# A change to a kernel

A Trainium2 kernel in Tile for eight cores. Each change is traced through the code before it is run; then its result is given, and at the end why.

## The inputs

From the reference program:

~~~python
D_MODEL = 1024
BATCH = 1
SEQ = 1024
DEPTH = 1
CHUNK = 64
MIX_WIDTH = D_MODEL
POOL_WIDTH = D_MODEL // 2
POOL_GROUPS = 4
POOL_GROUP_DIM = POOL_WIDTH // POOL_GROUPS
POOL_WINDOWS = (2, 4, 8, 16)
GDN_WIDTH = MIX_WIDTH - POOL_WIDTH
GDN_HEADS = 4
GDN_HEAD_DIM = GDN_WIDTH // GDN_HEADS
CONV_WIDTH = 4
D_FF = 4 * D_MODEL
EPS = 1e-6
IN_WIDTH = POOL_WIDTH + 4 * GDN_WIDTH + 2 * GDN_HEADS
kernel_name = "hybrid_pool_gdn_trunk"
_drawn_inputs = setup_float32
def setup_float32(seed: int = 0) -> dict:
    key = jax.random.key(0)
    ks = jax.random.split(key, 16)
    nrm = jax.random.normal
    H, Dh = GDN_HEADS, GDN_HEAD_DIM
    x = nrm(ks[0], (BATCH, SEQ, D_MODEL), jnp.float32)
    norm_mix = 1.0 + 0.02 * nrm(ks[1], (DEPTH, D_MODEL), jnp.float32)
    w_in = nrm(ks[2], (DEPTH, D_MODEL, IN_WIDTH), jnp.float32) * D_MODEL ** -0.5
    conv_w = nrm(ks[3], (DEPTH, CONV_WIDTH, 3 * GDN_WIDTH), jnp.float32) * CONV_WIDTH ** -0.5
    w_pool = nrm(ks[4], (DEPTH, POOL_GROUPS, POOL_GROUP_DIM, POOL_GROUP_DIM), jnp.float32) * POOL_GROUP_DIM ** -0.5
    pool_scale = 1.0 + 0.1 * nrm(ks[5], (DEPTH, POOL_WIDTH), jnp.float32)
    a_log = jnp.log(jax.random.uniform(ks[6], (DEPTH, H), jnp.float32, 1.0, 16.0))
    dt = jnp.exp(jax.random.uniform(ks[7], (DEPTH, H), jnp.float32, math.log(1e-3), math.log(1e-1)))
    dt_bias = dt + jnp.log(-jnp.expm1(-dt))
    gdn_norm = 1.0 + 0.02 * nrm(ks[8], (DEPTH, Dh), jnp.float32)
    w_out = nrm(ks[9], (DEPTH, MIX_WIDTH, D_MODEL), jnp.float32) * MIX_WIDTH ** -0.5
    norm_mlp = 1.0 + 0.02 * nrm(ks[10], (DEPTH, D_MODEL), jnp.float32)
    w_up = nrm(ks[11], (DEPTH, D_MODEL, D_FF), jnp.float32) * D_MODEL ** -0.5
    w_down = nrm(ks[12], (DEPTH, D_FF, D_MODEL), jnp.float32) * D_FF ** -0.5
    norm_final = 1.0 + 0.02 * nrm(ks[13], (D_MODEL,), jnp.float32)
    return {"x": x, "norm_mix": norm_mix, "w_in": w_in, "conv_w": conv_w, "w_pool": w_pool,
            "pool_scale": pool_scale, "a_log": a_log, "dt_bias": dt_bias, "gdn_norm": gdn_norm,
            "w_out": w_out, "norm_mlp": norm_mlp, "w_up": w_up, "w_down": w_down,
            "norm_final": norm_final}
def setup_float32(seed=0):
    import zlib
    import numpy as np
    out = dict(_drawn_inputs(seed))
    spreads = {}
    factors = {'norm_mix': 3.284,
     'gdn_norm': 20.044,
     'norm_mlp': 11.431,
     'norm_final': 20.313,
     'pool_scale': 2.874}
    for name, (base, spread) in spreads.items():
        noise = np.random.default_rng([zlib.crc32(name.encode()), seed]).standard_normal(out[name].shape)
        drawn = base * np.exp(spread * noise) if base else spread * noise
        out[name] = __import__('jax').numpy.asarray(drawn.astype(out[name].dtype))
    for name, factor in factors.items():
        out[name] = (out[name] * factor).astype(out[name].dtype)
    return out
def setup_inputs():
    return {k: jnp.asarray(v).astype(jnp.bfloat16) for k, v in setup_float32(0).items()}
~~~

## The kernel

This version passes the check below.

~~~python
import numpy as np
import ml_dtypes
import concourse.bass as bass
from concourse import mybir
F = mybir.ActivationFunctionType
A = mybir.AluOpType
BF = mybir.dt.bfloat16
F32 = mybir.dt.float32
G8 = [list(range(8))]
EPS = 1e-6
def input_shard_spec():
    ax = ("core_a", "core_b", "hbm")
    return {"w_up": (None, None, ax), "w_down": (None, ax, None), "norm_final": (ax,)}
def _tables():
    n = np.arange(128)
    part, free = n[:, None], n[None, :]
    ident = (part == free).astype(np.float32)
    neg = np.where(free > part, 0.0, -1e30).astype(np.float32)
    m0t = -((free > part) & (free // 8 == part // 8)).astype(np.float32)
    m0 = -((part > free) & (free // 8 == part // 8)).astype(np.float32)
    m1 = -((part > free) & (free // 32 == part // 32) & (free // 8 != part // 8)).astype(np.float32)
    m2 = -((part > free) & (free // 32 != part // 32)).astype(np.float32)
    table = np.stack([ident, neg, m0t, m0, m1, m2], axis=1).astype(ml_dtypes.bfloat16)
    upper = (part <= free).astype(np.float32)
    core = np.ones((8, 65), np.float32)
    core[0, 0] = 0.0
    for c in range(8):
        for g, w in enumerate((2, 4, 8, 16)):
            core[c, 1 + 16 * g:17 + 16 * g] = 1.0 / np.minimum(c * 128 + np.arange(16) + 1, w)
    return table, upper, core
def kernel(tc, ins, outs):
    nc = tc.nc
    table_np, upper_np, core_np = _tables()
    d_table = nc.inline_tensor(table_np, name="c_table")
    d_upper = nc.inline_tensor(upper_np, name="c_upper")
    d_core = nc.inline_tensor(core_np, name="c_core")
    x = ins["x"][0]
    w_in = ins["w_in"][0].rearrange("(k p) n -> p k n", p=128)
    nc.allow_non_contiguous_dma(reason="small parameter loads").__enter__()
    ET = mybir.EngineType
    pid = nc.sync.partition_id()
    nc.scalar.preload_act_table_set("natural_log_exp_and_others")
    with tc.sbuf_pool(name="sb", bufs=1) as sb, tc.psum_pool(name="ps", bufs=3) as ps:
        with tc.manual_schedule(engines={ET.PE, ET.SP, ET.Activation, ET.DVE}):
            share = {}
            for tag, bufs, names in (
                ("f2", 4, "k_ex v_ex q_ex zex rk ro junkh hT sqh hb"),
                ("b1", 6, "k_cv k_sg v_cv v_sg q_cv q_sg zc zs rkb og rob"),
                ("prj", 2, "k_pr v_pr q_pr"),
                ("wkat", 1, "wk aT"),
                ("dg", 3, "dg4 dg8 dg0"),
                ("u2t", 4, "u2_0 u2_1 u2_2 u2_3"),
            ):
                for nm_ in names.split():
                    share[nm_] = (tag, bufs)
            def T(shape, dt, name, tag=None, bufs=1):
                tag, bufs = share.get(name, (tag or name, bufs))
                return sb.tile(shape, dt, name=name, tag=tag, bufs=bufs)
            def P(tag, dt=F32):
                return ps.tile([128, 512] if dt == F32 else [128, 1024], dt, tag=tag, name="ps_" + tag, bufs=4 if tag == "l" else 2)
            tab = T([128, 6, 128], BF, "tab")
            nc.scalar.dma_start(out=tab[:], in_=d_table[:, :, :])
            ident = tab[:, 0, :]
            rows = T([56, 128], BF, "rows")
            rows2 = T([16, 128], BF, "rows2")
            nc.scalar.dma_start(out=rows[8:56, :], in_=ins["conv_w"][0].rearrange("j (t p) -> (j t) p", p=128))
            nc.scalar.dma_start(out=rows[0:8, :], in_=ins["norm_mix"][0].rearrange("(k p) -> k p", p=128))
            x_sb = T([128, 1024], BF, "x_sb")
            xh = T([16, 1024], BF, "xh")
            core = T([128, 65], F32, "core")
            nc.sync.dma_start(out=x_sb[:], in_=x[bass.ds(pid * 128, 128), :])
            nc.sync.dma_start(out=xh[:], in_=x[bass.ds(((pid + 7) % 8) * 128 + 112, 16), :])
            w_ab = T([128, 8, 8], BF, "w_ab")
            nc.sync.dma_start(out=w_ab[:], in_=w_in[:, :, 2560:2568])
            wk = T([128, 8, 512], BF, "wk")
            nc.sync.dma_start(out=wk[:, :, 0:256], in_=w_in[:, :, 1024:1280])
            nc.sync.dma_start(out=core[:], in_=d_core[bass.ds(pid, 1), :].to_broadcast([128, 65]))
            nc.sync.dma_start(out=wk[:, :, 256:512], in_=w_in[:, :, 1280:1536])
            al = T([128, 4], BF, "al")
            dtb = T([128, 4], BF, "dtb")
            nc.sync.dma_start(out=al[:], in_=ins["a_log"][:, :].to_broadcast([128, 4]))
            nc.sync.dma_start(out=dtb[:], in_=ins["dt_bias"][:, :].to_broadcast([128, 4]))
            upper = T([128, 128], F32, "upper")
            nc.sync.dma_start(out=upper[:], in_=d_upper[:, :])
            nc.sync.dma_start(out=rows2[0:4, :], in_=ins["pool_scale"][0].rearrange("(g p) -> g p", p=128))
            nc.sync.dma_start(out=rows2[4:5, :], in_=ins["gdn_norm"][:, :])
            nc.sync.dma_start(out=rows2[5:13, :], in_=ins["norm_mlp"][0].rearrange("(k p) -> k p", p=128))
            wv = T([128, 8, 512], BF, "wv")
            nc.sync.dma_start(out=wv[:], in_=w_in[:, :, 1536:2048])
            wq = T([128, 8, 512], BF, "wq")
            nc.sync.dma_start(out=wq[:], in_=w_in[:, :, 512:1024])
            wp = T([128, 8, 512], BF, "wp")
            nc.sync.dma_start(out=wp[:], in_=w_in[:, :, 0:512])
            wpool = T([128, 4, 128], BF, "wpool")
            nc.sync.dma_start(out=wpool[:], in_=ins["w_pool"][0].rearrange("g c d -> c g d"))
            wz = T([128, 8, 512], BF, "wz")
            nc.sync.dma_start(out=wz[:], in_=w_in[:, :, 2048:2560])
            wo = T([128, 8, 1024], BF, "wo")
            nc.sync.dma_start(out=wo[:], in_=ins["w_out"][0].rearrange("(k p) n -> p k n", p=128))
            wup = T([128, 8, 512], BF, "wup")
            nc.sync.dma_start(out=wup[:], in_=ins["w_up"][0].rearrange("(k p) n -> p k n", p=128))
            wdn = T([128, 4, 1024], BF, "wdn")
            nc.sync.dma_start(out=wdn[:], in_=ins["w_down"][0].rearrange("(k p) n -> p k n", p=128))
            wfb = T([128, 128], BF, "wfb")
            nc.sync.dma_start(out=wfb[:], in_=ins["norm_final"][:].unsqueeze(0).to_broadcast([128, 128]))
            ones_bf = T([128, 512], BF, "ones_bf")
            nc.gpsimd.memset(ones_bf[:], 1.0)
            ones = ones_bf[:, 0:128]
            epsb = T([128, 1], F32, "epsb")
            nc.gpsimd.memset(epsb[:], EPS)
            ones_f = T([128, 128], F32, "ones_f")
            nc.gpsimd.memset(ones_f[:], 1.0)
            mean_bf = T([128, 128], BF, "mean_bf")
            nc.gpsimd.memset(mean_bf[:], 1.0 / 128)
            epsq = T([128, 1], F32, "epsq")
            nc.gpsimd.memset(epsq[:], EPS * EPS * 128)
            Sall = T([128, 8, 64], BF, "Sall")
            nc.gpsimd.memset(Sall[:, 0, :], 0.0)
            def act(out, in_, func, **kw):
                return nc.scalar.activation(out=out, in_=in_, func=func, **kw)
            def stt(out, in0, scalar, in1, op0, op1, **kw):
                return nc.vector.scalar_tensor_tensor(out=out, in0=in0, scalar=scalar, in1=in1, op0=op0, op1=op1, **kw)
            def tt(out, in0, in1, op, eng=None):
                return (eng or nc.vector).tensor_tensor(out=out, in0=in0, in1=in1, op=op)
            def ts(out, in0, s1, s2, op0, op1=None, eng=None):
                kw = {} if op1 is None else {"op1": op1}
                return (eng or nc.vector).tensor_scalar(out=out, in0=in0, scalar1=s1, scalar2=s2, op0=op0, **kw)
            def cp(out, in_, dve):
                return nc.vector.tensor_copy(out=out, in_=in_) if dve else act(out, in_, F.Copy)
            mm = nc.tensor.matmul
            def tr(out, in_, idn):
                return nc.tensor.transpose(out=out, in_=in_, identity=idn)
            warm = P("l")
            def warm_up(n):
                for i in range(n):
                    mm(warm[:], lhsT=ones, rhs=ones_bf[:], start=True, stop=True)
            warm_up(3)
            par = T([128, 72], F32, "par")
            pp = P("g", BF)
            tr(pp[:, 0:56], rows[0:56, :], tab[0:56, 0, 0:56])
            nc.vector.tensor_copy(out=par[:, 0:56], in_=pp[:, 0:56])
            warm_up(5)
            def build_diag(t0, eng, lo=0, hi=16, d=None):
                d = d or T([128, 16, 128], BF, f"dg{t0}")
                for i in range(lo, hi):
                    j, h = divmod(i, 4)
                    c = 8 + j * 12 + t0 + h
                    ts(d[:, i, :], ident, par[:, c:c + 1], None, A.mult, eng=eng)
                return d
            dgk = build_diag(4, nc.vector, 0, 3)
            def build_diag_pool(t0):
                d = T([128, 16, 128], BF, f"dg{t0}")
                cols = par[:, 8:56].rearrange("p (j t) -> p j t", j=4)[:, :, t0:t0 + 4]
                for j in range(4):
                    tt(d[:, 4 * j:4 * j + 4, :], ident.unsqueeze(1).to_broadcast([128, 4, 128]), cols[:, j, :].unsqueeze(2).to_broadcast([128, 4, 128]), A.mult, eng=nc.gpsimd)
                return d
            dgv = build_diag_pool(8)
            dgq = build_diag_pool(0)
            ss = T([128, 4], F32, "ss")
            junk = T([128, 1024], BF, "junk")
            junkh = T([128, 1024], BF, "junkh")
            act(junk[:, 0:512], x_sb[:, 0:512], F.Square, accum_out=ss[:, 0:1])
            stt(junkh[:, 0:512], x_sb[:, 512:1024], 1.0, x_sb[:, 512:1024], A.mult, A.mult, accum_out=ss[:, 1:2])
            r = T([128, 4], F32, "r")
            tt(r[:, 0:1], ss[:, 0:1], ss[:, 1:2], A.add)
            act(r[:, 1:2], r[:, 0:1], F.Ln, scale=1.0 / 1024, bias=epsb[:])
            act(r[:, 2:3], r[:, 1:2], F.Exp, scale=-0.5)
            act(junk[0:16, 512:1024], xh[:, 0:512], F.Square, accum_out=ss[0:16, 2:3])
            stt(junkh[0:16, 512:1024], xh[:, 512:1024], 1.0, xh[:, 512:1024], A.mult, A.mult, accum_out=ss[0:16, 3:4])
            dr = T([128, 128], BF, "dr")
            ts(dr[:], ident, r[:, 2:3], None, A.mult)
            rh = T([16, 4], F32, "rh")
            tt(rh[:, 0:1], ss[0:16, 2:3], ss[0:16, 3:4], A.add)
            act(rh[:, 1:2], rh[:, 0:1], F.Ln, scale=1.0 / 1024, bias=epsb[0:16, :])
            act(rh[:, 2:3], rh[:, 1:2], F.Exp, scale=-0.5)
            drh = T([16, 16], BF, "drh")
            ts(drh[:], tab[0:16, 0, 0:16], rh[:, 2:3], core[0:16, 0:1], A.mult, A.mult)
            uT = T([128, 8, 144], BF, "uT")
            pA, pB, pH = P("g"), P("g"), P("l")
            for k in range(8):
                mm((pA if k < 4 else pB)[:, (k % 4) * 128:(k % 4) * 128 + 128], lhsT=x_sb[:, k * 128:(k + 1) * 128], rhs=dr[:], start=True, stop=True)
            warm_up(3)
            for k in range(8):
                mm(pH[:, k * 16:k * 16 + 16], lhsT=xh[:, k * 128:(k + 1) * 128], rhs=drh[:], start=True, stop=True)
            v4 = lambda p: p[:].rearrange("p (h t) -> p h t", h=4)
            tt(uT[:, 0:4, 16:144], v4(pA), par[:, 0:4].unsqueeze(2).to_broadcast([128, 4, 128]), A.mult)
            for k in range(4, 8):
                act(uT[:, k, 16:144], pB[:, (k % 4) * 128:(k % 4) * 128 + 128], F.Copy, scale=par[:, k:k + 1])
            tt(uT[:, :, 0:16], pH[:, 0:128].rearrange("p (k t) -> p k t", k=8), par[:, 0:8].unsqueeze(2).to_broadcast([128, 8, 16]), A.mult)
            warm_up(2)
        with tc.manual_schedule(engines={ET.PE, ET.SP}):
            def proj_mm(w, dst, h, lo=0, hi=8, off=0):
                for k in range(lo, hi):
                    mm(dst, lhsT=w[:, k, h * 128:(h + 1) * 128], rhs=uT[:, k, off:144], start=(k == 0), stop=(k == 7))
            def proj_gen(w, pr, dves):
                for hp in range(2):
                    p = P("g")
                    pv = p[:, 0:288].rearrange("p (h t) -> p h t", h=2)
                    for hh in range(2):
                        for q in range(2):
                            proj_mm(w, pv[:, hh, :], hp * 2 + hh, 4 * q, 4 * q + 4)
                            yield
                    cp(pr[:, 2 * hp:2 * hp + 2, :], pv, dves[hp])
            def conv_gen(dg, pr, cv, out, ex, sg, order=(0, 1)):
                for hp in order:
                    pc = P("g")
                    for hh in range(2):
                        h = hp * 2 + hh
                        for j in range(4):
                            mm(pc[:, hh * 128:(hh + 1) * 128], lhsT=dg[:, 4 * j + h, :], rhs=pr[:, h, 13 + j:141 + j], start=(j == 0), stop=(j == 3))
                        yield
                    sl = slice(hp * 256, hp * 256 + 256)
                    ts(cv[:, sl], pc[:, 0:256], -40.0, None, A.max)
                    act(ex[:, sl], cv[:, sl], F.Exp, scale=-1.0)
                    act(ex[:, sl], ex[:, sl], F.Ln, bias=1.0)
                    act(sg[:, sl], ex[:, sl], F.Exp, scale=-1.0)
                    tt(out[:, 2 * hp:2 * hp + 2, :].rearrange("p h t -> p (h t)"), cv[:, sl], sg[:, sl], A.mult)
            def tiles(nm):
                return (T([128, 4, 144], BF, nm + "_pr"), T([128, 512], BF, nm + "_cv"), T([128, 4, 128], BF, nm + "_T"), T([128, 512], F32, nm + "_ex"), T([128, 512], BF, nm + "_sg"))
            def run(gen, n=10 ** 6):
                for _ in range(n):
                    try:
                        next(gen)
                    except StopIteration:
                        return False
                return True
            pab = P("l")
            for k in range(8):
                mm(pab[:, 0:8], lhsT=uT[:, k, 16:144], rhs=w_ab[:, k, :], start=(k == 0), stop=(k == 7))
            expA = T([128, 4], F32, "expA")
            arg = T([128, 8], F32, "arg")
            t_a = T([128, 4], F32, "t_a")
            g = T([128, 4], F32, "g")
            sqb = T([128, 4], F32, "sqb")
            act(expA[:], al[:], F.Exp)
            tt(t_a[:], pab[:, 0:4], dtb[:], A.add)
            ts(arg[:, 4:8], pab[:, 4:8], -1.0, 40.0, A.mult, A.min)
            stt(arg[:, 0:4], t_a[:], -1.0, t_a[:], A.mult, A.min)
            act(arg[:], arg[:], F.Exp)
            act(arg[:], arg[:], F.Ln, bias=1.0)
            act(sqb[:], arg[:, 4:8], F.Exp, scale=-1.0)
            stt(g[:], t_a[:], 0.0, arg[:, 0:4], A.max, A.add)
            stt(g[:], g[:], -1.0, expA[:], A.mult, A.mult)
            ug = T([128, 4, 128], F32, "ug")
            dsb = T([128, 4, 128], BF, "dsb")
            for h in range(4):
                ts(ug[:, h, :], upper[:], g[:, h:h + 1], None, A.mult)
            tt(dsb[:], ident.unsqueeze(1).to_broadcast([128, 4, 128]), sqb[:].unsqueeze(2).to_broadcast([128, 4, 128]), A.mult, eng=nc.gpsimd)
            degl = T([128, 4, 128], BF, "degl")
            k_pr, k_cv, kT, k_ex, k_sg = tiles("k")
            gk = proj_gen(wk, k_pr, (True, False))
            run(gk, 4)
            build_diag(4, nc.vector, 3, 10, dgk)
            run(gk)
            build_diag(4, nc.vector, 10, 16, dgk)
            v_pr, v_cv, vT, v_ex, v_sg = tiles("v")
            gvp = proj_gen(wv, v_pr, (False, False))
            gck = conv_gen(dgk, k_pr, k_cv, kT, k_ex, k_sg)
            run(gck, 2)
            pgc = P("l")
            mm(pgc[:, 0:4], lhsT=upper[:], rhs=g[:], start=True, stop=True)
            gc = T([128, 4], F32, "gc")
            ngc = T([128, 4], F32, "ngc")
            run(gck, 2)
            run(gck)
            pg = P("l")
            pgv = pg[:].rearrange("p (h i) -> p h i", h=4)
            mm(pg[:], lhsT=ones_f[:], rhs=ug[:].rearrange("p h i -> p (h i)"), start=True, stop=True)
            run(gvp, 1)
            run(gvp, 2)
            kh = T([128, 4, 128], BF, "kh")
            sqk = T([128, 512], BF, "sqk")
            rk = T([128, 512], F32, "rk")
            rkb = T([128, 512], BF, "rkb")
            pns = [None, None]
            def k_norm_a(hp):
                sl = slice(hp * 256, hp * 256 + 256)
                kv = kT[:, 2 * hp:2 * hp + 2, :].rearrange("p h t -> p (h t)")
                tt(sqk[:, sl], kv, kv, A.mult)
                pns[hp] = P("l")
                mm(pns[hp][:, 0:256], lhsT=ones, rhs=sqk[:, sl], start=True, stop=True)
            def k_norm_b(hp):
                sl = slice(hp * 256, hp * 256 + 256)
                kv = kT[:, 2 * hp:2 * hp + 2, :].rearrange("p h t -> p (h t)")
                act(rk[:, sl], pns[hp][:, 0:256], F.Ln, bias=epsb[:])
                act(rkb[:, sl], rk[:, sl], F.Exp, scale=-0.5)
                tt(kh[:, 2 * hp:2 * hp + 2, :].rearrange("p h t -> p (h t)"), kv, rkb[:, sl], A.mult)
            EG = T([128, 512], BF, "EG")
            gl = T([128, 4], F32, "gl")
            egl = T([128, 4], F32, "egl")
            kds = T([128, 4], F32, "kds")
            nsbeg = T([128, 4], F32, "nsbeg")
            Dst = T([128, 4, 128], BF, "Dst")
            DT = T([128, 4, 128], BF, "DT")
            nc.vector.tensor_copy(out=gc[:], in_=pgc[:, 0:4])
            ts(ngc[:], pgc[:, 0:4], -1.0, None, A.mult)
            nc.vector.tensor_copy(out=gl[:], in_=pgv[:, :, 127])
            mm(pg[:], lhsT=ident, rhs=tab[:, 1, :].unsqueeze(1).to_broadcast([128, 4, 128]), start=False, stop=True, skip_group_check=True)
            for h in range(4):
                act(Dst[:, h, :], pgv[:, h, :], F.Exp, bias=ngc[:, h:h + 1])
            k_norm_a(0)
            psb = P("l")
            mm(psb[:], lhsT=ones, rhs=dsb[:].rearrange("p h i -> p (h i)"), start=True, stop=True)
            tt(DT[:], psb[:].rearrange("p (h i) -> p h i", h=4), Dst[:], A.mult)
            run(gvp, 2)
            def mask(i):
                return tab[:, 1 + i, :].unsqueeze(1).to_broadcast([128, 4, 128])
            k_norm_a(1)
            D0T = T([128, 4, 128], BF, "D0T")
            tt(D0T[:], DT[:], mask(1), A.mult)
            pdt = P("l", BF)
            for h in range(4):
                tr(pdt[:, h * 128:(h + 1) * 128], DT[:, h, :], ident)
            Dn = T([128, 4, 128], BF, "Dn")
            nc.vector.tensor_copy(out=Dn[:].rearrange("p h i -> p (h i)"), in_=pdt[:, 0:512])
            D0 = T([128, 4, 128], BF, "D0")
            tt(D0[:], Dn[:], mask(2), A.mult)
            D1 = T([128, 4, 128], BF, "D1")
            tt(D1[:], Dn[:], mask(3), A.mult, eng=nc.gpsimd)
            D2 = T([128, 4, 128], BF, "D2")
            tt(D2[:], Dn[:], mask(4), A.mult, eng=nc.gpsimd)
            for hp in range(2):
                k_norm_b(hp)
                run(gvp, 1)
            tt(kds[:], gl[:], gc[:], A.subtract)
            act(egl[:], gl[:], F.Exp)
            act(kds[:], kds[:], F.Exp)
            act(nsbeg[:], gc[:], F.Exp)
            stt(nsbeg[:], nsbeg[:], -1.0, sqb[:], A.mult, A.mult)
            L0T = T([128, 4, 128], BF, "L0T")
            L0 = T([128, 4, 128], BF, "L0")
            L0I = T([128, 4, 128], BF, "L0I")
            KK = T([128, 4, 128], BF, "KK")
            L1 = T([128, 4, 128], BF, "L1")
            L2 = T([128, 4, 128], BF, "L2")
            pks = []
            for hp in range(2):
                pk = P("l")
                pks.append(pk[:, 0:256].rearrange("p (h t) -> p h t", h=2))
                for hh in range(2):
                    mm(pks[hp][:, hh, :], lhsT=kh[:, 2 * hp + hh, :], rhs=kh[:, 2 * hp + hh, :], start=True, stop=True)
            idb2 = ident.unsqueeze(1).to_broadcast([128, 2, 128])
            for hp in range(2):
                hs = slice(2 * hp, 2 * hp + 2)
                cp(KK[:, hs, :], pks[hp], hp == 1)
                tt(L0T[:, hs, :], KK[:, hs, :], D0T[:, hs, :], A.mult)
                tt(L0[:, hs, :], KK[:, hs, :], D0[:, hs, :], A.mult)
            for hp in range(2):
                hs = slice(2 * hp, 2 * hp + 2)
                tt(L0I[:, hs, :], L0[:, hs, :], idb2, A.add)
                tt(L1[:, hs, :], KK[:, hs, :], D1[:, hs, :], A.mult, eng=nc.gpsimd)
            for h in range(4):
                ts(degl[:, h, :], ident, egl[:, h:h + 1], None, A.mult, eng=nc.gpsimd)
            for hp in range(2):
                hs = slice(2 * hp, 2 * hp + 2)
                tt(L2[:, hs, :], KK[:, hs, :], D2[:, hs, :], A.mult, eng=nc.gpsimd)
            Dinc = T([128, 4, 128], BF, "Dinc")
            tt(Dinc[:], Dst[:], ident.unsqueeze(1).to_broadcast([128, 4, 128]), A.add, eng=nc.gpsimd)
            run(gvp)
            rhs = T([128, 4, 256], BF, "rhs")
            kd = T([128, 4, 128], BF, "kd")
            ktok = T([128, 4, 128], BF, "ktok")
            def ktok_gen():
                pkt = P("g", BF)
                for h in range(4):
                    tr(pkt[:, h * 128:(h + 1) * 128], kh[:, h, :], ident)
                yield
                act(ktok[:].rearrange("p h t -> p (h t)"), pkt[:, 0:512], F.Copy)
                tt(rhs[:, :, 128:256], ktok[:], nsbeg[:].unsqueeze(2).to_broadcast([128, 4, 128]), A.mult, eng=nc.gpsimd)
                tt(kd[:], ktok[:], kds[:].unsqueeze(2).to_broadcast([128, 4, 128]), A.mult, eng=nc.gpsimd)
                yield
            def vtok_gen():
                pvt = P("g", BF)
                for h in range(4):
                    tr(pvt[:, h * 128:(h + 1) * 128], vT[:, h, :], ident)
                yield
                for h in range(4):
                    act(rhs[:, h, 0:128], pvt[:, h * 128:(h + 1) * 128], F.Copy, scale=sqb[:, h:h + 1])
                    if h % 2:
                        yield
            q_pr, q_cv, qT, q_ex, q_sg = tiles("q")
            ppr = T([128, 4, 144], F32, "ppr")
            pso = [T([128, 4, 144], F32, f"pso{i}") for i in range(2)]
            inv = T([128, 4, 128], F32, "inv")
            pl = T([128, 4, 128], BF, "pl")
            for gi, w in enumerate((2, 4, 8, 16)):
                nc.gpsimd.memset(inv[:, gi, 16:128], 1.0 / w)
            nc.gpsimd.tensor_copy(out=inv[:, :, 0:16], in_=core[:, 1:65].rearrange("p (g t) -> p g t", g=4))
            def pool_sums():
                prev = ppr
                for i, d in enumerate((1, 2, 4, 8)):
                    nx = pso[i % 2]
                    lo = 2 * d - 1
                    tt(nx[:, i:4, lo:144], prev[:, i:4, lo:144], prev[:, i:4, lo - d:144 - d], A.add, eng=nc.gpsimd)
                    tt(inv[:, i, :], nx[:, i, 16:144], inv[:, i, :], A.mult, eng=nc.gpsimd)
                    prev = nx
                tt(pl[:], inv[:], ppr[:, :, 16:144], A.subtract, eng=nc.gpsimd)
            def fill_gen():
                yield from ktok_gen()
                pg2 = P("g")
                mm(pg2[:], lhsT=ones_f[:], rhs=ug[:].rearrange("p h i -> p (h i)"), start=True, stop=True)
                act(EG[:], pg2[:], F.Exp)
                yield
                yield from conv_gen(dgv, v_pr, v_cv, vT, v_ex, v_sg)
                gp = proj_gen(wp, ppr, (False, False))
                for _ in range(6):
                    next(gp)
                    yield
                yield from vtok_gen()
                yield from gp
                pool_sums()
                yield from proj_gen(wq, q_pr, (False, False))
            fills = fill_gen()
            def link(hp, lv, prods, names, adds):
                pts = [P("l") for _ in prods]
                for n, prod in enumerate(prods):
                    for hh in range(2):
                        o = pts[n][:, hh * 128:hh * 128 + 128]
                        terms = prod(hh)
                        for i, (a, b) in enumerate(terms):
                            mm(o, lhsT=a, rhs=b, start=(i == 0), stop=(i == len(terms) - 1))
                outs_ = []
                for n, nm in enumerate(names):
                    t = T([128, 2, 128], BF, f"{nm}_{lv}_{hp}", tag=f"lk{hp}{n}" if lv < 8 else None, bufs=3 if lv < 8 else 1)
                    src_ = pts[n][:, 0:256].rearrange("p (h i) -> p h i", h=2)
                    if adds[n] is None:
                        cp(t[:], src_, (n == 0) if len(names) == 2 else (hp == 0))
                    else:
                        tt(t[:], src_, adds[n], A.add)
                    outs_.append(t)
                return outs_
            I = ident
            cur, TT_ = [None, None], [None, None]
            c0, c1 = [None, None], [None, None]
            for hp in range(2):
                a = lambda hh, t, hp=hp: t[:, 2 * hp + hh, :]
                c0[hp] = link(hp, 0, [lambda hh: [(a(hh, L0T), a(hh, L0))], lambda hh: [(a(hh, L0), a(hh, L0T))]], ["A2", "A2T"], [None, None])
                run(fills, 1)
            for hp in range(2):
                a = lambda hh, t, hp=hp: t[:, 2 * hp + hh, :]
                b2, b2t = c0[hp]
                c1[hp] = link(hp, 1, [lambda hh: [(b2t[:, hh, :], a(hh, L0I))], lambda hh: [(b2[:, hh, :], b2t[:, hh, :]), (I, I)]], ["X", "A4T"], [L0I[:, 2 * hp:2 * hp + 2, :], None])
                run(fills, 1)
            for hp in range(2):
                X, a4t = c1[hp]
                cur[hp] = link(hp, 2, [lambda hh: [(a4t[:, hh, :], X[:, hh, :])], lambda hh: [(X[:, hh, :], a4t[:, hh, :])]], ["T", "TT"], [None, None])
                run(fills, 1)
            for lv, L in ((3, L1), (6, L2)):
                NN, QX = [None, None], [None, None]
                for hp in range(2):
                    t_, tt_ = cur[hp]
                    NN[hp] = link(hp, lv, [lambda hh: [(tt_[:, hh, :], L[:, 2 * hp + hh, :])], lambda hh: [(L[:, 2 * hp + hh, :], tt_[:, hh, :])]], ["N", "NT"], [None, None])
                    run(fills, 1)
                for hp in range(2):
                    t_, tt_ = cur[hp]
                    n_, nt_ = NN[hp]
                    QX[hp] = link(hp, lv + 1, [lambda hh: [(nt_[:, hh, :], t_[:, hh, :])], lambda hh: [(n_[:, hh, :], nt_[:, hh, :]), (I, I)]], ["X", "Q2"], [t_[:], None])
                    run(fills, 1)
                for hp in range(2):
                    x_, q_ = QX[hp]
                    if lv == 6:
                        (TT_[hp],) = link(hp, 8, [lambda hh: [(x_[:, hh, :], q_[:, hh, :])]], ["TT"], [None])
                    else:
                        cur[hp] = link(hp, lv + 2, [lambda hh: [(q_[:, hh, :], x_[:, hh, :])], lambda hh: [(x_[:, hh, :], q_[:, hh, :])]], ["T", "TT"], [None, None])
                    run(fills, 1)
            VK = T([128, 4, 256], BF, "VK")
            for h in range(4):
                p = P("l")
                mm(p[:, 0:256], lhsT=TT_[h // 2][:, h % 2, :], rhs=rhs[:, h, :], start=True, stop=True)
                cp(VK[:, h, :], p[:, 0:256], h % 2 == 0)
            src = T([128, 8, 192], BF, "src")
            srcv = src[:].rearrange("p (h c) f -> p h c f", c=2)
            for hp in range(2):
                p, pb = P("l"), P("l")
                for hh in range(2):
                    h = 2 * hp + hh
                    mm(p[:, hh * 128:hh * 128 + 128], lhsT=ident, rhs=degl[:, h, :], start=True, stop=False)
                    mm(p[:, hh * 128:hh * 128 + 128], lhsT=VK[:, h, 128:256], rhs=kd[:, h, :], start=False, stop=True)
                for hh in range(2):
                    h = 2 * hp + hh
                    mm(pb[:, hh * 128:hh * 128 + 128], lhsT=kd[:, h, :], rhs=VK[:, h, 0:128], start=True, stop=True)
                hs = slice(2 * hp, 2 * hp + 2)
                nc.vector.tensor_copy(out=srcv[:, hs, 0, 0:128], in_=p[:, 0:256].rearrange("p (h f) -> p h f", h=2))
                act(srcv[:, hs, :, 128:192], pb[:, 0:256].rearrange("p (h c f) -> p h c f", h=2, c=2), F.Copy)
                nc.vector.tensor_copy(out=srcv[:, hs, 1, 0:128], in_=srcv[:, hs, 0, 0:128])
            dst = T([128, 8, 192], BF, "dst")
            with tc.collective(replica_groups=G8, shared_outs=[dst[:]], sems=1) as cc:
                inc = cc.remote_dma_broadcast_einops(dst[:], src[:], remote_sem=cc.sems[0], rearrange="R p S f -> S p R f")
                cc.wait_inc(cc.sems[0], inc, acquire=[dst[:]])
            mixT = T([128, 8, 128], BF, "mixT")
            sqq = T([128, 512], BF, "sqq")
            qd = T([128, 512], BF, "qd")
            aiT = T([128, 4, 128], BF, "aiT")
            QE = T([128, 512], BF, "QE")
            zc, zex = T([128, 512], BF, "zc"), T([128, 512], F32, "zex")
            zs, zg = T([128, 512], BF, "zs"), T([128, 512], BF, "zg")
            ph = [P("h"), P("h")]
            def hblk(c):
                return ph[c // 4][:, (c % 4) * 128:(c % 4) * 128 + 128]
            def proj_z(h):
                proj_mm(wz, pz[:, h * 128:(h + 1) * 128], h, 0, 8, 16)
            run(fills)
            pq = P("l", BF)
            tr(pq[:, 0:13], rows2[0:13, :], tab[0:13, 0, 0:13])
        with tc.manual_schedule(engines={ET.PE, ET.SP, ET.DVE}):
            qTf = qT[:].rearrange("p h t -> p (h t)")
            def step(c):
                p = P("l")
                mm(p[:, 0:64], lhsT=ident, rhs=dst[:, c, 128:192], start=True, stop=False)
                mm(p[:, 0:64], lhsT=dst[:, c, 0:128], rhs=Sall[:, c, :], start=False, stop=True)
                nc.vector.tensor_copy(out=Sall[:, c + 1, :], in_=p[:, 0:64])
            def conv_mm(hp):
                pc = P("g")
                for hh in range(2):
                    h = hp * 2 + hh
                    for j in range(4):
                        mm(pc[:, hh * 128:(hh + 1) * 128], lhsT=dgq[:, 4 * j + h, :], rhs=q_pr[:, h, 13 + j:141 + j], start=(j == 0), stop=(j == 3))
                sl = slice(hp * 256, hp * 256 + 256)
                ts(q_cv[:, sl], pc[:, 0:256], -40.0, None, A.max)
                act(q_ex[:, sl], q_cv[:, sl], F.Exp, scale=-1.0)
                act(q_ex[:, sl], q_ex[:, sl], F.Ln, bias=1.0)
                act(q_sg[:, sl], q_ex[:, sl], F.Exp, scale=-1.0)
            def q_mul(hp):
                sl = slice(hp * 256, hp * 256 + 256)
                tt(qTf[:, sl], q_cv[:, sl], q_sg[:, sl], A.mult)
            def z_exp(hp):
                sl = slice(hp * 256, hp * 256 + 256)
                ts(zc[:, sl], pz[:, sl], -40.0, None, A.max)
                act(zex[:, sl], zc[:, sl], F.Exp, scale=-1.0)
                act(zex[:, sl], zex[:, sl], F.Ln, bias=1.0)
                act(zs[:, sl], zex[:, sl], F.Exp, scale=-1.0)
            nc.vector.tensor_copy(out=par[:, 56:69], in_=pq[:, 0:13])
            nc.vector.tensor_copy(out=Sall[:, 1, :], in_=dst[:, 0, 128:192])
            step(1)
            conv_mm(0)
            step(2)
            conv_mm(1)
            step(3)
            pz = P("g")
            proj_z(0)
            step(4)
            proj_z(1)
            q_mul(0)
            step(5)
            for c in range(4):
                mm(hblk(c), lhsT=x_sb[:, c * 128:(c + 1) * 128], rhs=ident, start=(c % 4 == 0), stop=False, skip_group_check=True)
            q_mul(1)
            step(6)
            Sin = T([128, 8, 64], BF, "Sin")
            with tc.collective(replica_groups=G8, shared_outs=[Sin[:]], sems=1) as cc:
                inc = cc.remote_dma_broadcast_einops(Sin[:], Sall[:], remote_sem=cc.sems[0], rearrange="R p S f -> S p R f")
                cc.wait_inc(cc.sems[0], inc, acquire=[Sin[:]])
            pqk = P("g")
            for h in range(4):
                mm(pqk[:, h * 128:(h + 1) * 128], lhsT=kh[:, h, :], rhs=qT[:, h, :], start=True, stop=True)
            tt(qd[:], qTf, EG[:], A.mult)
            act(sqq[:], qTf, F.Square, scale=float((EPS * 128) ** 0.5))
            tt(aiT[:].rearrange("p h t -> p (h t)"), pqk[:], Dinc[:].rearrange("p h t -> p (h t)"), A.mult)
            proj_z(2)
            proj_z(3)
            pqe = P("l")
            for h in range(4):
                sl = slice(h * 128, h * 128 + 128)
                mm(pqe[:, sl], lhsT=ident, rhs=qd[:, sl], start=True, stop=False)
                mm(pqe[:, sl], lhsT=VK[:, h, 128:256], rhs=aiT[:, h, :], start=False, stop=True)
            z_exp(0)
            z_exp(1)
            nc.vector.tensor_copy(out=QE[:], in_=pqe[:])
            po = [P("l"), P("l")]
            for h in range(4):
                mm(po[h // 2][:, (h % 2) * 128:(h % 2) * 128 + 128], lhsT=VK[:, h, 0:128], rhs=aiT[:, h, :], start=(h % 2 == 0), stop=False, skip_group_check=True)
            for c in range(4, 8):
                mm(hblk(c), lhsT=x_sb[:, c * 128:(c + 1) * 128], rhs=ident, start=(c % 4 == 0), stop=False, skip_group_check=True)
            for hp in range(2):
                for hh in range(2):
                    h = 2 * hp + hh
                    mm(po[hp][:, hh * 128:hh * 128 + 128], lhsT=Sin[:, 2 * h:2 * h + 2, :], rhs=QE[:, h * 128:h * 128 + 128], start=False, stop=True, skip_group_check=True)
            pu = P("g")
            for gi in range(4):
                mm(pu[:, gi * 128:gi * 128 + 128], lhsT=wpool[:, gi, :], rhs=pl[:, gi, :], start=True, stop=True)
            sqo = T([128, 512], BF, "sqo")
            og = T([128, 512], BF, "og")
            ro = T([128, 512], F32, "ro")
            rob = T([128, 512], BF, "rob")
            pno = [None, None]
            for hp in range(2):
                sl = slice(hp * 256, hp * 256 + 256)
                act(sqo[:, sl], po[hp][:, 0:256], F.Square)
            tt(mixT[:, 0:4, :], pu[:].rearrange("p (h t) -> p h t", h=4), par[:, 56:60].unsqueeze(2).to_broadcast([128, 4, 128]), A.mult)
            for hp in range(2):
                sl = slice(hp * 256, hp * 256 + 256)
                stt(zg[:, sl], zc[:, sl], par[:, 60:61], zs[:, sl], A.mult, A.mult)
            def wo_part(ks, last):
                for c in range(8):
                    for k in ks:
                        mm(hblk(c), lhsT=wo[:, k, c * 128:(c + 1) * 128], rhs=mixT[:, k, :], start=False, stop=(last and k == ks[-1]), skip_group_check=True)
            for hp in range(2):
                sl = slice(hp * 256, hp * 256 + 256)
                pno[hp] = P("g")
                mm(pno[hp][:, 0:256], lhsT=ones, rhs=sqq[:, sl], start=True, stop=False)
                mm(pno[hp][:, 0:256], lhsT=mean_bf[:], rhs=sqo[:, sl], start=False, stop=True)
                act(ro[:, sl], pno[hp][:, 0:256], F.Ln, bias=epsq[:])
                act(rob[:, sl], ro[:, sl], F.Exp, scale=-0.5)
                tt(og[:, sl], po[hp][:, 0:256], zg[:, sl], A.mult)
            wo_part((0, 1, 2, 3), False)
            for hp in range(2):
                sl = slice(hp * 256, hp * 256 + 256)
                tt(mixT[:, 4 + 2 * hp:6 + 2 * hp, :].rearrange("p h t -> p (h t)"), og[:, sl], rob[:, sl], A.mult)
                wo_part((4 + 2 * hp, 5 + 2 * hp), hp == 1)
            u2 = [T([128, 8, 32], BF, f"u2_{j}") for j in range(4)]
            ua = [T([128, 8, 8, 32], BF, f"ua_{j}") for j in range(4)]
            hT = T([128, 8, 128], BF, "hT")
            sqh = T([128, 8, 128], BF, "sqh")
            for j in range(4):
                for b in range(2):
                    tt(u2[j][:, 4 * b:4 * b + 4, :], v4(ph[b])[:, :, 32 * j:32 * j + 32], par[:, 61 + 4 * b:65 + 4 * b].unsqueeze(2).to_broadcast([128, 4, 32]), A.mult)
            for b in range(2):
                act(hT[:, 4 * b:4 * b + 4, :], v4(ph[b]), F.Copy)
                act(sqh[:, 4 * b:4 * b + 4, :], hT[:, 4 * b:4 * b + 4, :], F.Square)
            with tc.collective(replica_groups=G8, shared_outs=[t[:] for t in ua], sems=4, stream="up") as cc:
                incs = [cc.remote_dma_broadcast_einops(ua[j][:], u2[j][:], remote_sem=cc.sems[j], repeat="R p k t -> S p R k t") for j in range(4)]
                for j in range(4):
                    cc.wait_inc(cc.sems[j], incs[j], acquire=[ua[j][:]])
            def aux():
                pt = P("l", BF)
                for k in range(8):
                    tr(pt[:, k * 128:(k + 1) * 128], hT[:, k, :], ident)
                hb = T([128, 1024], BF, "hb")
                nc.vector.tensor_copy(out=hb[:], in_=pt[:])
                pss = P("l")
                for k in range(8):
                    mm(pss[:, 0:1], lhsT=sqh[:, k, :], rhs=ones_bf[:, 0:1], start=(k == 0), stop=(k == 7))
                r2 = T([128, 1], F32, "r2")
                act(r2[:], pss[:, 0:1], F.Ln, scale=1.0 / 1024, bias=epsb[:])
                act(r2[:], r2[:], F.Exp, scale=-1.0)
                hc = T([128, 8, 128], BF, "hc")
                r2a = T([128, 8, 1], F32, "r2a")
                with tc.collective(replica_groups=G8, shared_outs=[hc[:], r2a[:]], sems=2, stream="aux") as cc:
                    i0 = cc.remote_dma_broadcast_einops(hc[:], hb[:].rearrange("p (s c) -> p s c", s=8), remote_sem=cc.sems[0], rearrange="R p S c -> S p R c")
                    i1 = cc.remote_dma_broadcast_einops(r2a[:], r2[:], remote_sem=cc.sems[1], repeat="R p f -> S p R f")
                    cc.wait_inc(cc.sems[0], i0, acquire=[hc[:]])
                    cc.wait_inc(cc.sems[1], i1, acquire=[r2a[:]])
                return hc, r2a
            aT = T([128, 4, 8, 128], BF, "aT")
            def up(j, fp):
                p = P("g")
                for ff in range(2):
                    f = fp * 2 + ff
                    for k in range(8):
                        mm(p[:, ff * 256:ff * 256 + 256], lhsT=wup[:, k, f * 128:(f + 1) * 128], rhs=ua[j][:, :, k, :], start=(k == 0), stop=(k == 7))
                rl = sb.tile([128, 2, 8, 32], BF, name="rl", bufs=2)
                act(rl[:].rearrange("p f r t -> p (f r t)"), p[:], F.Relu)
                tt(aT[:, fp * 2:fp * 2 + 2, :, 32 * j:32 * j + 32], rl[:], rl[:], A.mult)
            up(0, 0)
            hc, r2a = aux()
            for j in range(4):
                for fp in range(2):
                    if (j, fp) != (0, 0):
                        up(j, fp)
            out = outs[0][0]
            rcv = [T([128, 4, 8, 128], BF, "rcv0", tag="wv"), T([128, 4, 8, 128], BF, "rcv1", tag="wq")]
            ga = [T([128, 4, 8, 65], F32, "ga0", tag="wp"), T([128, 4, 8, 65], F32, "ga1", tag="wz")]
        with tc.manual_schedule(engines={ET.PE, ET.SP, ET.Activation, ET.DVE}), tc.collective(replica_groups=G8, shared_outs=[t[:] for t in rcv + ga], sems=16, stream="tail") as cc:
            fins = [None] * 8
            rfs = [None] * 8
            def down(R):
                part = sb.tile([128, 1024], BF, name="part", tag="dg", bufs=3)
                for n in range(2):
                    sl = slice(n * 512, n * 512 + 512)
                    p = P("l")
                    for k in range(4):
                        mm(p[:], lhsT=aT[:, k, R, :], rhs=wdn[:, k, sl], start=(k == 0), stop=(k == 3))
                    cp(part[:, sl], p[:], R == 7 and n == 1)
                dst_ = rcv[R // 4][:, R % 4]
                inc = cc.remote_dma_broadcast_einops(dst_, part[:].rearrange("p (s c) -> p s c", s=8), remote_sem=cc.sems[2 * R], rearrange="R p S c -> S p R c")
                cc.wait_inc(cc.sems[2 * R], inc, acquire=[dst_])
            def gather(R, between):
                q = rcv[R // 4][:, R % 4]
                a4 = sb.tile([128, 4, 128], BF, name="a4", bufs=2)
                a2 = sb.tile([128, 2, 128], BF, name="a2", bufs=2)
                a1 = sb.tile([128, 128], BF, name="a1", bufs=2)
                y = sb.tile([128, 128], F32, name="y", bufs=2)
                msg = sb.tile([128, 65], F32, name="msg", bufs=3)
                tt(a4[:], q[:, 0:4, :], q[:, 4:8, :], A.add)
                between()
                tt(a2[:], a4[:, 0:2, :], a4[:, 2:4, :], A.add)
                tt(a1[:], a2[:, 0, :], a2[:, 1, :], A.add)
                stt(y[:], a1[:], r2a[:, R, :], hc[:, R, :], A.mult, A.add)
                act(junk[:, 0:128], y[:], F.Square, accum_out=msg[:, 64:65])
                tt(msg[:, 0:64].bitcast(BF), y[:], wfb[:], A.mult)
                dst_ = ga[R // 4][:, R % 4]
                inc = cc.remote_dma_broadcast_einops(dst_, msg[:], remote_sem=cc.sems[2 * R + 1], repeat="R p f -> S p R f")
                cc.wait_inc(cc.sems[2 * R + 1], inc, acquire=[dst_])
            def final_a(R):
                q = ga[R // 4][:, R % 4]
                rf = rfs[R] = sb.tile([128, 1], F32, name="rf", bufs=3)
                nc.vector.tensor_reduce(out=rf[:], in_=q[:, :, 64], axis=mybir.AxisListType.X, op=A.add)
                act(rf[:], rf[:], F.Ln, scale=1.0 / 1024, bias=epsb[:])
                act(rf[:], rf[:], F.Exp, scale=-0.5)
            def final_b(R):
                if R < 0:
                    return
                q = ga[R // 4][:, R % 4]
                fin = sb.tile([128, 8, 128], BF, name="fin", tag="f2", bufs=4)
                ts(fin[:], q[:, :, 0:64].bitcast(BF), rfs[R][:], None, A.mult)
                nc.sync.dma_start(out=out[R * 128:(R + 1) * 128, :], in_=fin[:].rearrange("p s c -> p (s c)"))
            for i in range(9):
                if i < 8:
                    down(i)
                if i >= 1:
                    gather(i - 1, lambda: final_b(i - 3))
                if i >= 2:
                    final_a(i - 2)
            final_b(6)
            final_a(7)
            final_b(7)
~~~

## The check

Each version is built for the chip and then run in the instruction-level simulator with its race detector on. The run must end, and the outputs must be finite and agree with the reference within bounds. A version can fail by a data race, a semaphore race, a deadlock, NaN or inf, wrong values, a read of memory that it has not written, or a refusal by the build. The simulator fills memory that was never written with NaN and refuses most reads of bytes that still belong to an earlier tile. Tile gives a tile its slot at its first write; tiles of one tag take their slots in the order in which the code first writes them, while other ready work may be reordered; a deadlock over slots is found when the kernel is built.

## Change 1, to the kernel above

~~~diff
--- before.py
+++ after.py
@@ -408,7 +408,6 @@
                     yield
                 yield from vtok_gen()
                 yield from gp
-                pool_sums()
                 yield from proj_gen(wq, q_pr, (False, False))
             fills = fill_gen()
             def link(hp, lv, prods, names, adds):
@@ -500,6 +499,7 @@
             def proj_z(h):
                 proj_mm(wz, pz[:, h * 128:(h + 1) * 128], h, 0, 8, 16)
             run(fills)
+            pool_sums()
             pq = P("l", BF)
             tr(pq[:, 0:13], rows2[0:13, :], tab[0:13, 0, 0:13])
         with tc.manual_schedule(engines={ET.PE, ET.SP, ET.DVE}):
~~~

### Trace

1. The diff, hunk by hunk.
 - Hunk 1 deletes `pool_sums()` from `fill_gen`, between `yield from gp` and `yield from proj_gen(wq, q_pr, (False, False))`.
 - Hunk 2 adds the same call after `run(fills)`, before `pq = P("l", BF)`, still inside the `{ET.PE, ET.SP}` block.
 - Touched buffers are `ppr`, `pso0`, `pso1`, `inv` and `pl`, all in SBUF. No PSUM tile, explicit semaphore or shape changes.

2. Instructions moved. Each of four trips traces two GpSimd `tensor_tensor` operations, and one subtraction follows, so nine instructions move together. All operands are SBUF tiles. The Trainium skill's PSUM page forbids GpSimd any PSUM operand; here `ppr` is an SBUF tile from `T([128, 4, 144], F32, "ppr")`, so the placement is legal.

3. Does the call still occur exactly once, after the data exists?
 - `run(fills)` loops up to 10**6 `next` calls until StopIteration, so `fill_gen` is exhausted.
 - `gp` yields 2 pairs x 2 heads x 2 halves = 8 times. Six are taken in the explicit loop, and `yield from gp` takes the rest.
 - Its last action is `cp(pr[:, 2 * hp:2 * hp + 2, :], pv, dves[hp])` for hp=1. Both copies into `ppr`, heads 0:2 and 2:4, are traced before the new call. Tile therefore sees them as earlier writes and orders the reads.

4. Unwritten reads within the sums, by hand.
 - i=0, d=1, lo=1: writes `pso0[:, 0:4, 1:144]`, reads `ppr` 1:144 and 0:143, which are fully written.
 - i=1, d=2, lo=3: writes `pso1[:, 1:4, 3:144]`, reads `pso0` 3:144 and 1:142, inside 1:144.
 - i=2, d=4, lo=7: writes `pso0[:, 2:4, 7:144]`, reads `pso1` from 3 on.
 - i=3, d=8, lo=15: writes `pso1[:, 3:4, 15:144]`, reads `pso0` from 7 to 136 and from 15, groups 3:4.
 - Each `inv` product reads columns 16:144, 128 wide, above every lo. The arithmetic is unchanged.

5. Is `inv` ready? The four `nc.gpsimd.memset(inv[:, gi, 16:128], 1.0 / w)` cover 16:128, and `tensor_copy` from `core[:, 1:65]` covers 0:16. Both lie before `fill_gen` is even defined. No line between rebinds `inv`, `ppr`, `pso` or `pl`; the closure reaches the same tiles.

6. Could first-write order within a tag now change? `pso0`, `pso1` and `pl` are first written later than before. None of these names, nor `ppr` or `inv`, occurs in `share`, so each has its own tag with bufs=1 and one tile. No other tile waits for their slots. The `lk` tags and the "f2", "b1" and "prj" tags see the same sequence as before.

7. Could PSUM rotation change? `pool_sums` allocates nothing with `P`. The order of "g" tiles, ending with the two for `wq`, is the same, and `ph` and `pq` follow as before. Closed.

8. Is the only consumer still after the producer? `mm(pu[:, gi * 128:gi * 128 + 128], lhsT=wpool[:, gi, :], rhs=pl[:, gi, :], ...)` stands in the next block, after the `Sin` collective. `pl` is written by the final subtraction at the new place, so the read is tracked as a RAW edge.

9. Could the new place after the `dst` collective form a cycle? The engine that the collective uses is not printed.
 - Suppose the sums stand behind a send and wait there. The `src` send depends on `VK`, `degl` and `kd`, none on `pl`, and peers send without needing `pl` either.
 - Suppose they precede the `Sin` send. They need only `ppr`, `inv` and `core`, all produced earlier from local work. PE issues the projection matmuls for `ppr` before any matmul that reads `dst`.
 - PE waits on `pl` only at `pu`, after the `Sin` matmuls; nothing that `pool_sums` reads comes after that. No edge runs back.

10. Neighbours on GpSimd. The sums read across partitions in no step: every operand covers the same 128 partitions, so the page's warning about one core reading another core's partitions does not bite, and Tile orders the chain. Sharing the port pair with VectorE can at most mean blocking, a matter of time only.

11. Weighing. The riskiest new access is the later read of `ppr` and write of `pl` around the collective. It closes with `run(fills)` ahead of the call and the `pu` matmul well behind it. The remaining doubt is the collective's unseen engine use. The forecast is a pass, with the same values.

Verdict before the run: it passes the check (chance of passing: 93 in 100).

### Result

The version passed the check.

## Why change 1 passed

A near version read memory that it had not written, or went out of bounds:

~~~text
concourse.bass_interp.WorkerFailure: Worker process crashed during simulation: 1 (exit code 1), 2 (exit code 1), 3 (exit code 1), 4 (exit code 1), 5 (exit code 1), 6 (exit code 1), 7 (exit code 1), 8 (exit code 1)
Worker 1 raised RuntimeError: Attempt to read data for sbuf tensor ppr_493 (id: 95) accessed memory that's partially uninitialized
(The other workers' errors are in this exception's `raised`, and on stderr.)
~~~

From that version to this one:

~~~diff
--- before.py
+++ after.py
@@ -487,5 +487,4 @@
                 inc = cc.remote_dma_broadcast_einops(dst[:], src[:], remote_sem=cc.sems[0], rearrange="R p S f -> S p R f")
                 cc.wait_inc(cc.sems[0], inc, acquire=[dst[:]])
-            pool_sums()
             mixT = T([128, 8, 128], BF, "mixT")
             sqq = T([128, 512], BF, "sqq")
@@ -501,4 +500,5 @@
                 proj_mm(wz, pz[:, h * 128:(h + 1) * 128], h, 0, 8, 16)
             run(fills)
+            pool_sums()
             pq = P("l", BF)
             tr(pq[:, 0:13], rows2[0:13, :], tab[0:13, 0, 0:13])
~~~

The risk is reading `ppr` before all of it has been written. `ppr` gets its data only from `cp(pr[:, 2 * hp:2 * hp + 2, :], pv, dves[hp])` inside `proj_gen(wp, ppr, (False, False))`, and that generator advances only as `fills` is stepped. In this version `run(fills)` stands directly before `pool_sums()`; it exhausts `fill_gen`, so both copies, groups 0:2 and 2:4, are traced earlier. Tile then makes the sums wait for them, and `pl` is complete before the `pu` matmul reads it.

The near version called `pool_sums()` just after the `dst` collective, ahead of `run(fills)`. By then the links have called `run(fills, 1)` 18 times, and the 18th step stops `fill_gen` at the eighth and last yield of `gp`, after its copy of groups 0:2 and before its copy of groups 2:4. The first sum reads `prev[:, i:4, lo:144]` with `prev = ppr` over all four groups, and the message names `ppr_493` as "partially uninitialized": by that count groups 2:4, whose copy was still to come. The rule is from the code and the message: dependencies follow trace order, and a generator's writes exist only once it has been stepped past them. The collective's `cc.wait_inc` itself holds no engine: by default it executes nothing and makes this core's later accesses to `dst` wait.

The trace in hindsight. The forecast was right, and step 3 decided it: `run(fills)` exhausts the generator, so both `ppr` copies precede the sums. Steps 4, 5 and 8 hold on recount: lower bounds 1, 3, 7 and 15, all below column 16, with `pl` read only at `pu`. Steps 9 and 11 left open the collective's unseen engine use; the run shows no deadlock, and the default `cc.wait_inc` itself executes nothing. Step 10's case for the cores on a chip is not settled by the simulator; it rests on every operand starting at partition 0 with the same 128 partitions, which keeps each core on its own data.

To carry over. When a call is moved out of a generator that is stepped bit by bit, count which of the generator's writes have been traced at the new place; a call ahead of the line that exhausts it can read a tile that is only partly written.
